# A change to a kernel

A Trainium2 kernel in raw Bass. Each change is traced through the code before it is run; then its result is given, and at the end why.

## The inputs

From the reference program:

~~~python
D_MODEL = 2048
BATCH = 1
SEQ = 256
DEPTH = 1
CTX_LEN = 256
GRID_W = 64
N_DIR = 2
MIX_WIDTH = D_MODEL
GLA_HEADS = 4
GLA_WIDTH = MIX_WIDTH // 2
GLA_DV = GLA_WIDTH // GLA_HEADS
GLA_DK = GLA_DV // 2
GLA_LR = 16
GLA_NORMALIZER = 16.0
MLSTM_HEADS = 4
MLSTM_WIDTH = MIX_WIDTH - GLA_WIDTH
MLSTM_DV = MLSTM_WIDTH // MLSTM_HEADS
MLSTM_DK = MLSTM_DV // 2
CHUNK = 64
D_FF = 128 * ((8 * D_MODEL // 3 + 127) // 128)
CONV_K = 3
EPS = 1e-6
PROJ_SIZES = (GLA_HEADS * GLA_DK, GLA_HEADS * GLA_DK, GLA_WIDTH, GLA_WIDTH, GLA_LR,
              MLSTM_HEADS * MLSTM_DK, MLSTM_HEADS * MLSTM_DK, MLSTM_WIDTH, MLSTM_WIDTH,
              N_DIR * 2 * MLSTM_HEADS)
PROJ_WIDTH = sum(PROJ_SIZES)
PROJ_SPLITS = tuple(int(s) for s in np.cumsum(PROJ_SIZES)[:-1])
DEPTH_2 = 2
PLE_DIM = 256
POOL_EXPAND = 2
E_POOL = POOL_EXPAND * D_MODEL
POOL_WINDOWS = (2, 4, 8, 16)
N_POOL_GROUPS = len(POOL_WINDOWS)
G_POOL = E_POOL // N_POOL_GROUPS
N_HEADS = D_MODEL // 128
V_DIM = 128
def setup_inputs(seed=0):
    out = dict(first_inputs(seed))
    for name, value in second_inputs(seed + 1).items():
        if name != "x":
            out[name + "_2"] = value
    return out
def setup_inputs(seed=0):
    import zlib
    import numpy as np
    out = dict(_drawn_inputs(seed))
    spreads = {}
    factors = {'mlstm_g_norm': 3.092,
     'conv_b': 8.0,
     'post_norm_2': 2.855,
     'pool_scale_2': 3.519,
     'mla_q_norm_2': 6.518,
     'mla_kv_norm_2': 4.033,
     'ple_norm_2': 23.098}
    for name, (base, spread) in spreads.items():
        noise = np.random.default_rng([zlib.crc32(name.encode()), seed]).standard_normal(out[name].shape)
        drawn = base * np.exp(spread * noise) if base else spread * noise
        out[name] = __import__('jax').numpy.asarray(drawn.astype(out[name].dtype))
    for name, factor in factors.items():
        out[name] = (out[name] * factor).astype(out[name].dtype)
    return out
~~~

## The kernel

This version passes the check below. Parts that the changes do not touch are left out, as marked.

~~~python
from contextlib import ExitStack
import numpy as np
import concourse.bass as bass
from concourse import mybir
F32 = mybir.dt.float32
F32R = mybir.dt.float32r
I32 = mybir.dt.int32
I8 = mybir.dt.int8
ALU = mybir.AluOpType
ACT = mybir.ActivationFunctionType
AX = mybir.AxisListType.X
P = 128
D = 2048
KD = D // P
T = 256
HEADS = 4
DK, DV = 128, 256
# ... lines 18 to 26 left out
SM_SCALE = (128 + 64) ** -0.5
LEVELS = (128, 64, 32, 16, 8, 4, 2, 1)
BLOCKS = 16
# ... lines 30 to 38 left out
BASE, COUNT, EVAC = {}, {}, {}
_s = _e = 0
for _n, _c, _v in PHASES:
    BASE[_n], COUNT[_n], EVAC[_n] = _s, _c, _e
# ... lines 43 to 57 left out
FILL = (16, 8, 4, 6, 6, 8, 48)
TWO_PI = (6.28125, 0.00193500518798828125, float(2 * np.pi - 6.28125 - 0.00193500518798828125))
# ... lines 60 to 72 stand in the diff
class Steps:
    def __init__(self, eng, sem, base=0):
        self.eng, self.sem, self.base, self.n = eng, sem, base, 0
    def start(self):
        self.eng.wait_ge(self.sem, self.base)
    def done(self, ins):
        ins.then_inc(self.sem, 1)
        self.n += 1
    def wait(self):
        if self.n:
            self.eng.wait_ge(self.sem, self.base + self.n)
def turns(eng, n, tail=0, lead=0):
    q = max((n - tail) // RING, 0)
    if q > lead + 1:
        for j in range(RING * lead):
            yield j // RING, j % RING
        with eng.Fori(lead, q) as i:
            for r in range(RING):
                yield i, r
    else:
        q = 0
    for j in range(RING * q, n):
        yield j // RING, j % RING
def build(nc, A, out):
    with ExitStack() as ctx:
        sems = {}
        def sem(name):
            if name not in sems:
                sems[name] = ctx.enter_context(nc.semaphore(name))
            return sems[name]
# ... lines 103 to 112 left out
        ones = at("ones", P, 68.75)
        ssq = at("ssq", T, 69.25)
        rs = at("rs", T, 70.25)
# ... lines 116 to 118 left out
        wk = lambda name, cols, kb, dt=F32, rows=P: at(name, cols, W0 + kb, dt, rows)
# ... lines 120 to 166 left out
        R = wk("R", KD * T, 134)
        tmpx = wk("tmpx", T, 118)
        tn = wk("tn", KD * T, 118)
# ... lines 170 to 172 left out
        acc = [wk("acc0", T, 122), wk("acc1", T, 123)]
        accb = [wk("accb0", T, 128), wk("accb1", T, 129)]
# ... lines 175 to 181 stand in the diff
        y2h, y2l = wk("y2h", 32 * T, 64, F32R), wk("y2l", 32 * T, 96, F32R)
        up = [wk("up0", UPW, 128), wk("up1", UPW, 129.0625)]
        ws = [wk("ws0", UPW, 130.125), wk("ws1", UPW, 131.1875)]
        pf = wk("pf", T, 132.25)
        gt = [wk("gt0", 2 * T, 128), wk("gt1", 2 * T, 130)]
        O = wk("O", KD * T, 0)
        ot = wk("ot", KD * T, 16)
        pj0 = wk("pj0", KD * T, 32)
# ... lines 190 to 196 stand in the diff
        kp = wk("kp", 2 * T, 26)
        cs = wk("cs", 2 * T, 28)
        sg2 = wk("sg2", 16 * T, 32)
        lath, latl = wk("lath", 8 * T, 48, F32R), wk("latl", 8 * T, 56, F32R)
        ssqk = wk("ssqk", T, 30)
        rsk = wk("rsk", T, 31)
# ... lines 203 to 209 left out
        tmpg = wk("tmpg", T, 53)
        s_ = [wk("s0", 384, 0), wk("s1", 384, 1.5)]
        p_ = [wk("p0", 384, 3), wk("p1", 384, 4.5)]
        pt = [wk("pt0", 384, 6), wk("pt1", 384, 7.5)]
# ... lines 214 to 217 left out
        pj1 = wk("pj1", KD * T, 16)
        ot1 = wk("ot1", KD * T, 32)
        fxh, fxl = wk("fxh", KD * T, 96, F32R), wk("fxl", KD * T, 112, F32R)
        pth1, ptl1, ptr1 = wk("pth1", 2 * T, 128, F32R), wk("ptl1", 2 * T, 130, F32R), wk("ptr1", 2 * T, 132)
        post = wk("post", T, 86, I32)
        ang = [wk(f"ang{i}", T, 87 + i) for i in range(4)]
        PS = [ctx.enter_context(nc.psum_tensor(f"ps{i}", [P, 512], F32)) for i in range(8)]
# ... lines 225 to 227 left out
        slot_used = sem("slot_used")
        evacuated = sem("evacuated")
        def v(name, j=0, n=1):
            return vec[:, bass.ds(VEC[name] + j, n)] if not isinstance(j, int) else \
                vec[:, VEC[name] + j:VEC[name] + j + n]
        def blk(t, j, n=1):
            return t[:, bass.ds(j * T, n * T)] if not isinstance(j, int) else t[:, j * T:(j + n) * T]
# ... lines 235 to 237 left out
        def where(phase, i, r):
            return BASE[phase] + RING * i + r
# ... lines 240 to 275 left out
        def _(act):
            def split(phase, i, r, ahead=2):
                t = where(phase, i, r) + ahead
                if isinstance(t, int) and t >= SLOTS:
                    return
                p = BASE[phase] + r + ahead
                if isinstance(i, int):
                    p += RING * i
                    i = 0
                act.wait_ge(raw_loaded[p % RING], 16 * (i + p // RING + 1 + loads_before(p) // RING))
                if not isinstance(t, int) or t >= 2:
                    act.wait_ge(slot_used, t - 1)
                for h in range(2):
                    c = slice(h * SLOT // 2, (h + 1) * SLOT // 2)
                    act.activation(HI[p % PAIR][:, c], RAW[p % RING][:, c], ACT.Copy).then_inc(hi_ready, 1)
            def round_hi(name, dst, src, quads=4, order=lambda q: q):
                for n in range(quads):
                    act.wait_ge(sem("operand_made"), reached("made", name, n + 1))
                    q = order(n)
                    act.activation(blk(dst, 4 * q, 4), blk(src, 4 * q, 4), ACT.Copy).then_inc(sem("operand_hi"), 1)
# ... lines 296 to 304 stand in the diff
                act.activation(mrows[n][:, :], PS[7][0:16, :], ACT.Copy).then_inc(sem("mod_rows"), 1)
            act.dma_start(vec[:, :], A["vec"]).then_inc(sem("vec_loaded"), 16)
            act.dma_start(eye[:, :], A["eye"]).then_inc(sem("eye_loaded"), 16)
            act.dma_start(xf[:, :], A["xt"]).then_inc(sem("x_loaded"), 16)
            for dst, name in ((lvl_words, "lvl"), (rep_sel, "rep_sel"), (sel_if, "sel_if"), (w_lr, "w_lr")):
                act.dma_start(dst[:, :], A[name]).then_inc(sem("tables_loaded"), 16)
            act.wait_ge(sem("vec_loaded"), 16)
            act.activation(csil[:, :], v("c2", 0, 2 * KD), ACT.Silu).then_inc(sem("c_act"), 1)
            act.wait_ge(sem("x_loaded"), 16)
            for s in range(2):
                act.activation(sq[s][:, :], blk(xf, KD * s, KD), ACT.Square).then_inc(sem("squares_ready"), 1)
# ... lines 316 to 378 left out
            for g in range(2):
                act.wait_ge(sem("gla_sum"), g + 1)
                act.activation(rgrp[:, g * 512:(g + 1) * 512], PS[4 + g][:, :], ACT.Sqrt, bias=v("eps"),
                               scale=1.0 / DV).then_inc(sem("gla_root"), 1)
# ... lines 383 to 401 left out
            for n in range(9):
# ... lines 403 to 413 left out
                if n >= 2 and d == 0:
# ... lines 415 to 417 left out
                    act.activation(rden[(h - 1) % 2][:, :], PS[7][:, 0:T], ACT.Sqrt, bias=v("eps"),
                                   scale=1.0 / DV).then_inc(sem("ml_root"), 1)
# ... lines 420 to 431 left out
            for i, r in turns(act, 2 * KF, lead=1):
# ... lines 433 to 435 left out
                if r % 2 == 0:
# ... lines 437 to 443 left out
                    act.activation(pad[b][:, :].rearrange("p (y x) -> p y x", x=66)[:, 1:1 + GRID_H, 1:1 + GRID_W],
                                   PS[r][:, 0:T].rearrange("p (y x) -> p y x", x=GRID_W), ACT.Copy).then_inc(sem("pad_ready"), 1)
                    act.activation(acc[b][:, :], PS[r][:, 0:T], ACT.Copy, scale=v("conv_w", 9 * j + 4)).then_inc(sem("gate_used"), 1)
                elif not first:
                    ff_hi(j - 1, 1 - b)
            ff_silu(KF - 1, 0)
            ff_hi(KF - 1, 0)
# ... lines 451 to 526 stand in the diff
                split("uq", s // 4, s % 4)
                act.wait_ge(slot_used, BASE["uq"] + s + 1)
                if s == 5:
                    act.wait_ge(sem("q_rot"), 1)
                for b in range(2):
                    dst = blk(qn, 4 * s + 2 * b, 2) if s < 4 else blk(qraw, 2 * b, 2)
                    ins = act.activation(dst, PS[2 * (s % 2) + b][:, :], ACT.Copy)
                ins.then_inc(evacuated, 1)
# ... lines 535 to 547 left out
            for n in range(NH + 2):
                if n < NH:
# ... lines 550 to 553 left out
                    for t, c in ((0, slice(0, P)), (1, slice(P, 3 * P))):
                        act.activation(p_[b][:, c], s_[b][:, c], ACT.Exp, bias=stat[:, 8 * n + t:8 * n + t + 1],
                                       scale=SM_SCALE, accum_out=stat[:, 8 * n + 2 + t:8 * n + 3 + t]).then_inc(sem("p_exp"), 1)
                if 1 <= n <= NH:
# ... lines 558 to 561 left out
                    act.activation(pt[h % 2][:, :], PS[4 + h % 2][:, 0:3 * P], ACT.Copy).then_inc(sem("pt_ready"), 1)
                if n >= 2:
# ... lines 564 to 579 stand in the diff
            own = Steps(dve, sem("vector_steps"))
            def split(phase, i, r, ahead=2):
                t = where(phase, i, r) + ahead
                if isinstance(t, int) and t >= SLOTS:
                    return
                p = BASE[phase] + r + ahead
                for h in range(2):
                    c = slice(h * SLOT // 2, (h + 1) * SLOT // 2)
                    dve.wait_ge(hi_ready, 2 * t + h + 1)
                    dve.tensor_tensor(LO[p % PAIR][:, c], RAW[p % RING][:, c], HI[p % PAIR][:, c].bitcast(F32),
                                      ALU.subtract).then_inc(lo_ready, 1)
            def recip(name, dst):
                dve.wait_ge(sem("norm_root"), reached("root", name, 1))
                own.done(dve.reciprocal(dst, dst))
                own.wait()
            def rest(name, q, hi, lo, src, at=None):
                dve.wait_ge(sem("operand_hi"), reached("hi", name, q + 1))
                q = q if at is None else at
                dve.tensor_tensor(blk(lo, 4 * q, 4), blk(src, 4 * q, 4), blk(hi, 4 * q, 4).bitcast(F32),
                                  ALU.subtract).then_inc(sem("operand_rest"), 1)
            def normed(name, src, gain, dst, hi, lo, inv=None, shift=None, quads=4):
                for q in range(quads + 1):
                    if q < quads:
                        for b in range(4 * q, 4 * q + 4):
                            ins = dve.scalar_tensor_tensor(blk(dst, b), blk(src, b), gain(b),
                                                           (inv(b) if inv else rs)[:, :], ALU.mult, ALU.mult)
                            if shift:
                                own.done(ins)
                        if shift:
                            own.wait()
                            for b in range(4 * q, 4 * q + 4):
                                ins = dve.tensor_scalar(blk(dst, b), blk(dst, b), shift(b), None, ALU.add)
                        ins.then_inc(sem("operand_made"), 1)
                    if q:
                        rest(name, q - 1, hi, lo, dst)
            def accumulate(st, src, tmp, total=ssq):
                st.start()
# ... lines 617 to 622 stand in the diff
                                  ALU.add).then_inc(sem("ssq_ready"), 1)
            def clear_ssq():
                own.done(dve.memset(ssq[:, :], 0.0))
                own.wait()
            dve.memset(ones[:, :], 1.0).then_inc(sem("ones_ready"), 1)
            own.done(dve.memset(cwin[:, :], 0.0))
            own.wait()
# ... lines 630 to 634 left out
                dve.wait_ge(sem("squares_ready"), reached("squares", "n1", s + 1))
                dve.tensor_reduce(ssqx[:, s * T:(s + 1) * T], sq[s][:, :].rearrange("p (k t) -> p t k", t=T), AX,
                                  ALU.add).then_inc(sem("ssq_ready"), 1)
# ... lines 638 to 681 left out
            for n in range(8):
                step = 1 if n < 4 else -1
                for s, dst in ((0, cumx), (1, cumc)):
                    src = loga[:, n * 512 + s * T:n * 512 + (s + 1) * T][:, ::step]
# ... lines 686 to 781 left out
            for n in range(9):
# ... lines 783 to 798 left out
                if n >= 1:
# ... lines 800 to 811 left out
                    n2 = PS[4 + d][:, :].rearrange("p (a t) -> p a t", t=T)
# ... lines 813 to 842 left out
                accumulate(Steps(dve, sem("square_steps"), reached("steps", "n2") + 2 * u), blk(R, u), tmpx)
# ... lines 844 to 890 left out
            for i, r in turns(dve, KF):
                split("down", i, r)
            dve.wait_ge(slot_used, BASE["down"] + KF)
            for b in range(KD):
                ins = dve.scalar_tensor_tensor(blk(R, b), PS[b // 2][:, (b % 2) * T:(b % 2 + 1) * T],
# ... lines 896 to 923 stand in the diff
                            st.done(dve.tensor_tensor(dst[:, 16:UPW], src[:, 16:UPW], src[:, 16 - lag:UPW - lag], ALU.add))
                            st.wait()
                            src = dst
                        st.done(dve.tensor_tensor(src[:, 16:32], src[:, 16:32], v("corr", 16 * g, 16), ALU.mult))
                        st.wait()
                        dve.scalar_tensor_tensor(pf[:, :], src[:, 16:UPW], 1.0 / WINDOWS[g], up[r % 2][:, 16:UPW],
                                                 ALU.mult, ALU.subtract).then_inc(sem("pool_made"), 1)
                        dve.wait_ge(sem("pool_hi"), u + 1)
                        dve.tensor_tensor(blk(pl, u), pf[:, :], blk(ph, u).bitcast(F32), ALU.subtract).then_inc(sem("pool_x"), 1)
# ... lines 933 to 939 stand in the diff
                dve.wait_ge(slot_used, where("group", i, r) + 1)
                dve.wait_ge(sem("y2_x"), s)
                for a in range(2):
                    ins = dve.scalar_tensor_tensor(gt[r % 2][:, a * T:(a + 1) * T], PS[r % 2][:, a * T:(a + 1) * T],
                                                   vec[:, bass.ds(2 * s + (VEC["pscale"] + a), 1)], blk(sg, 2 * s + a),
                                                   ALU.mult, ALU.mult)
                ins.then_inc(evacuated, 1)
# ... lines 947 to 989 stand in the diff
            own.done(dve.tensor_scalar(ang[0][:, :], ang[2][:, :], v("invf"), None, ALU.mult))
            own.wait()
            own.done(dve.tensor_scalar(ang[3][:, :], ang[0][:, :], float(1 / (2 * np.pi)), None, ALU.mult))
            own.wait()
            own.done(dve.tensor_scalar(ang[3][:, :], ang[3][:, :], 12582912.0, None, ALU.add))
            own.wait()
            own.done(dve.tensor_scalar(ang[3][:, :], ang[3][:, :], -12582912.0, None, ALU.add))
            own.wait()
            for part in TWO_PI:
                own.done(dve.scalar_tensor_tensor(ang[0][:, :], ang[3][:, :], -part, ang[0][:, :], ALU.mult, ALU.add))
                own.wait()
            own.done(dve.tensor_scalar(ang[0][:, :], ang[0][:, :], 3.1415925, -3.1415925, ALU.min, ALU.max))
# ... lines 1002 to 1008 stand in the diff
                cos, sin = cs[:, 0:T], cs[:, T:2 * T]
                own.wait()
                for n, (a, c) in enumerate(((x1, cos), (x2, sin), (x2, cos), (x1, sin))):
                    own.done(dve.tensor_tensor(rt[n][:, :], a, c, ALU.mult))
                own.wait()
                own.done(dve.tensor_tensor(d1, rt[0][:, :], rt[1][:, :], ALU.subtract))
                ins = dve.tensor_tensor(d2, rt[2][:, :], rt[3][:, :], ALU.add)
# ... lines 1016 to 1021 stand in the diff
                    accumulate(Steps(dve, sem("square_steps"), reached("steps", "q") + 2 * j), blk(ql, j), rt[3], ssq if j < 4 else ssqk)
                if j == 9:
# ... lines 1024 to 1033 stand in the diff
                if s >= 4:
                    dve.wait_ge(evacuated, EVAC["uq"] + s + 1)
                    for a in range(2):
                        m = 2 * (s - 4) + a
                        rotate(blk(qp, m), blk(qp, 4 + m), blk(qraw, 2 * a), blk(qraw, 2 * a + 1), a and "q_rot")
            for name in ("uk", "uv"):
# ... lines 1040 to 1045 stand in the diff
                    c = 8 * n
                    dve.wait_ge(sem("scores_done"), n + 1)
                    if n >= 2:
                        dve.wait_ge(sem("p_exp"), 2 * (n - 1))
                    dve.tensor_tensor(s_[b][:, :], PS[b][:, 0:3 * P], maska[:, :], ALU.add).then_inc(sem("s_masked"), 1)
# ... lines 1051 to 1064 left out
                if 2 <= n <= NH + 1:
# ... lines 1066 to 1069 left out
                    dve.tensor_tensor(yt[h % 2][:, :], PS[2 + h % 2][:, 0:T], blk(sg2, h), ALU.mult).then_inc(sem("o_made"), 1)
                if n >= 3:
                    h = n - 3
# ... lines 1073 to 1088 stand in the diff
                kw = dict(skip_group_check=True)
                if swap:
                    pe.matmul(o, ah, wh, start=start, stop=False, **kw)
                    pe.matmul(o, ah, wl, start=False, stop=False, **kw)
                    return pe.matmul(o, al, wh, start=False, stop=stop, **kw)
                pe.matmul(o, wh, ah, start=start, stop=False, **kw)
                pe.matmul(o, wh, al, start=False, stop=False, **kw)
                return pe.matmul(o, wl, ah, start=False, stop=stop, **kw)
            def slot(phase, i, r, product, count=BLOCKS):
                s = where(phase, i, r)
                p = (BASE[phase] + r) % PAIR
                for n in range(count):
                    if n % (count // 2) == 0:
                        pe.wait_ge(lo_ready, 2 * s + n // (count // 2) + 1)
                    c = slice(n * SLOT // count, (n + 1) * SLOT // count)
                    ins = product(n, HI[p][:, c], LO[p][:, c])
# ... lines 1105 to 1112 stand in the diff
                u = 4 * i + r
                if not isinstance(u, int) or EVAC[phase] + u - 1 > 0:
                    pe.wait_ge(evacuated, EVAC[phase] + u - 1)
                out_block(phase, i, r, ah, al, r % 2, operand)
            def sum_squares(name, kind, o=None, src=None):
                done = dict(SHARED[kind])[name]
                pe.wait_ge(sem({"steps": "square_steps", "ssq": "ssq_ready"}[kind]), reached(kind, name, done))
# ... lines 1120 to 1125 stand in the diff
                ins = pe.matmul(PS[7][0:16, :], cwin[:, lo:lo + 16], RAW[place][:, n * 512:(n + 1) * 512], start=start, stop=stop,
                                skip_group_check=True)
# ... lines 1128 to 1146 left out
            pe.wait_ge(sem("ssq_ready"), reached("ssq", "n1", 2))
            pe.wait_ge(sem("ones_ready"), 1)
            pe.matmul(PS[2][:, :], ones[:, :], ssqx[:, :], start=True, stop=True).then_inc(sem("norm_sum"), 1)
# ... lines 1150 to 1158 left out
                        pe.wait_ge(sem("operand_rest"), reached("x", "x1", n // 2 + 2))
# ... lines 1160 to 1195 left out
            for d in range(2):
# ... lines 1197 to 1206 left out
                for g in range(2):
                    if d:
                        pe.wait_ge(sem("state_ready"), 2)
                    for h in (2 * g, 2 * g + 1):
                        for t in range(2):
                            ins = pe.matmul(PS[2 + g][:, (h % 2) * DV:(h % 2 + 1) * DV], kend_t[:, t * 512 + h * P:t * 512 + (h + 1) * P],
                                            V[:, (2 + t) * 2048 + h * DV:(2 + t) * 2048 + (h + 1) * DV], start=t == 0, stop=t == 1,
                                            skip_group_check=True)
# ... lines 1215 to 1339 left out
            def k_major(phase, ah, al):
# ... lines 1341 to 1348 left out
                        one(i, r, 4 * i + r)
# ... lines 1350 to 1359 stand in the diff
                pe.wait_ge(evacuated, EVAC["group"] + u - 1)
                slot("group", i, r, lambda n, h, l: mm3(
                    PS[r % 2][:, (n // 8) * T:(n // 8 + 1) * T], h, l, blk(ph, 8 * i + n % 8), blk(pl, 8 * i + n % 8),
# ... lines 1363 to 1386 stand in the diff
            pe.wait_ge(evacuated, EVAC["uq"])
            for name, n_slots, first in (("uq", 6, 0), ("uk", 4, 4)):
                for s in range(n_slots):
                    e = EVAC[name] + (s - 1)
                    pe.wait_ge(evacuated, e)
# ... lines 1392 to 1404 left out
            for n in range(NH + 2):
                if n < NH:
# ... lines 1407 to 1409 left out
                    for t in range(2):
# ... lines 1411 to 1413 left out
                        for a in range(2):
                            ins = pe.matmul(o, qp[row:row + 32, (4 * a + m) * T + t * P:(4 * a + m) * T + (t + 1) * P],
                                            kp[row:row + 32, a * T:a * T + (t + 1) * P], start=False, stop=a == 1,
                                            skip_group_check=True)
# ... lines 1418 to 1426 left out
                if n >= 2:
# ... lines 1428 to 1433 left out
                    pe.matmul(o[:, 0:P], va, w[:, 0:P], start=True, stop=True, skip_group_check=True)
                    pe.matmul(o[:, P:T], va, w[:, P:2 * P], start=True, stop=False, skip_group_check=True)
                    pe.matmul(o[:, P:T], vb, w[:, 2 * P:3 * P], start=False, stop=True,
                              skip_group_check=True).then_inc(sem("pv_done"), 1)
# ... lines 1438 to 1448 stand in the diff
def slots(w):
    b = blocks(w)
    n, _, kb, _ = b.shape
    per = BLOCKS // kb
    return b.reshape(n // per, per, P, kb, P).transpose(0, 2, 1, 3, 4).reshape(n // per, P, SLOT)
# ... lines 1454 to 1463 left out
def lay_out(x):
    A = {}
# ... lines 1466 to 1548 left out
~~~

## The check

Each version is built for the chip and then run in the instruction-level simulator with its race detector on. The run must end, and the outputs must be finite and agree with the reference within bounds. A version can fail by a data race, a semaphore race, a deadlock, NaN or inf, wrong values, a read of memory that it has not written, or a refusal by the build. The simulator fills memory that was never written with NaN and refuses most reads of bytes that still belong to an earlier tile.

## Change 1, to the kernel above

~~~diff
--- before.py
+++ after.py
@@ -60,13 +60,14 @@
 SHARED = {
     "sum": [(n, 1) for n in ("n1", "n2", "nf", "np", "post0", "ple0", "m", "q", "kv", "post1", "ple1")],
     "root": [(n, 1) for n in ("n1", "n2", "nf", "np", "post0", "ple0", "m", "q", "kv", "post1", "ple1")],
-    "ssq": [("n1", 2)] + [(n, 1) for n in ("nf", "np", "post0", "ple0", "ple1")],
+    "ssq": [("n1", 2)] + [(n, 1) for n in ("np", "ple0", "ple1")],
     "part": [(n, 4) for n in ("nf", "np", "ple0", "ple1")],
     "squares": [("n1", 2), ("nf", 4), ("np", 4), ("post0", 8), ("ple0", 4), ("ple1", 4)],
     "steps": [("n2", 32), ("m", 32), ("q", 8), ("kv", 8), ("post1", 32)],
 }
-for _k in ("made", "hi", "x"):
-    SHARED[_k] = [("x1", 8), ("y", 4), ("n2", 4), ("np", 4), ("ple0", 4), ("m", 4), ("lat", 2), ("ple1", 4)]
+SHARED["made"] = [("x1", 8), ("y", 4), ("n2", 4), ("lat", 2)]
+for _k in ("hi", "x"):
+    SHARED[_k] = [("x1", 8), ("y", 4), ("n2", 4), ("np", 4), ("ple0", 4), ("m", 16), ("lat", 2), ("ple1", 4)]
 def reached(kind, name, n=0):
     names = [a for a, _ in SHARED[kind]]
     return sum(c for _, c in SHARED[kind][:names.index(name)]) + n
@@ -175,7 +176,6 @@
         sil = [wk("sil0", T, 124), wk("sil1", T, 125)]
         ht = [wk("ht0", T, 126), wk("ht1", T, 127)]
         UPW = 16 + T
-        pnt = wk("pnt", KD * T, 64)
         xph, xpl = wk("xph", KD * T, 96, F32R), wk("xpl", KD * T, 112, F32R)
         ph, pl = wk("ph", 32 * T, 0, F32R), wk("pl", 32 * T, 32, F32R)
         sg = wk("sg", 32 * T, 64)
@@ -190,7 +190,7 @@
         pth0, ptl0, ptr0 = wk("pth0", 2 * T, 48, F32R), wk("ptl0", 2 * T, 50, F32R), wk("ptr0", 2 * T, 52)
         gxh, gxl = wk("gxh", KD * T, 64, F32R), wk("gxl", KD * T, 80, F32R)
         sgt = [wk("sgt0", T, 54), wk("sgt1", T, 55)]
-        mnt = wk("mnt", KD * T, 0)
+        rsq = wk("rsq", T, 14.5)
         xmh, xml = wk("xmh", KD * T, 96, F32R), wk("xml", KD * T, 112, F32R)
         ql = wk("ql", 8 * T, 16)
         kpr = wk("kpr", 2 * T, 24)
@@ -296,9 +296,13 @@
             def root(name, dst, src, n):
                 act.wait_ge(sem("norm_sum"), reached("sum", name, 1))
                 act.activation(dst, src, ACT.Sqrt, bias=v("eps"), scale=1.0 / n).then_inc(sem("norm_root"), 1)
-            def square(name, dst, src, quads=4):
-                for q in range(quads):
+            def square(name, dst, src, gain=None, hi=None):
+                for q in range(4):
                     act.wait_ge(sem("part_ready"), reached("part", name, q + 1))
+                    if hi:
+                        for b in range(4 * q, 4 * q + 4):
+                            ins = act.activation(blk(hi, b), blk(src, b), ACT.Copy, scale=v(gain, b))
+                        ins.then_inc(sem("operand_hi"), 1)
                     act.activation(blk(dst, 4 * q, 4), blk(src, 4 * q, 4), ACT.Square).then_inc(sem("squares_ready"), 1)
             def mod_rows(n):
                 act.wait_ge(mod_used, ROUND * (n + 1))
@@ -451,76 +455,77 @@
             for i, r in turns(act, KF):
                 split("down", i, r)
             square("nf", tn, R)
-            root("nf", rs[:, :], PS[2][:, 0:T], D)
-            square("np", tn, R)
+            root("nf", rs[:, :], PS[0][:, 0:T], D)
+            square("np", tn, R, "pre0", xph)
             root("np", rs[:, :], PS[2][:, 0:T], D)
-            round_hi("np", xph, pnt)
             for g in range(4):
                 with act.Fori(2 * g, 2 * g + 2) as i:
                     for r in range(4):
                         split("pool_in", i, r)
                         u = 4 * i + r
-                        act.wait_ge(slot_used, where("pool_in", i, r) + 1)
-                        if g == 0 and r == 0:
-                            act.wait_ge(sem("ups_zeroed"), 1)
-                        act.activation(up[r % 2][:, 16:UPW], PS[r % 2][:, 0:T], ACT.Copy).then_inc(evacuated, 1)
                         act.wait_ge(sem("pool_made"), u + 1)
                         act.activation(blk(ph, u), pf[:, :], ACT.Copy).then_inc(sem("pool_hi"), 1)
             with act.Fori(8, 16) as i:
                 for r in range(4):
                     split("pool_in", i, r)
-                    act.wait_ge(slot_used, where("pool_in", i, r) + 1)
-                    act.activation(blk(sg, 4 * i + (r - 32)), PS[r % 2][:, 0:T], ACT.Silu).then_inc(evacuated, 1)
+                    act.wait_ge(evacuated, EVAC["pool_in"] + (4 * i + (r + 1)))
+                    act.activation(blk(sg, 4 * i + (r - 32)), blk(sg, 4 * i + (r - 32)), ACT.Silu).then_inc(sem("sg_ready"), 1)
             for i, r in turns(act, 16):
                 split("group", i, r)
                 s = 4 * i + r
                 act.wait_ge(evacuated, EVAC["group"] + s + 1)
                 act.activation(blk(y2h, 2 * s, 2), gt[r % 2][:, :], ACT.Copy).then_inc(sem("y2_hi"), 1)
+            def p_operand(tag, ptr, pth):
+                act.dma_start(ptr[:, :], A["pt"][:, tag * 2 * T:(tag + 1) * 2 * T]).then_inc(sem(f"p{tag}_loaded"), 16)
+                act.wait_ge(sem(f"p{tag}_loaded"), 16)
+                act.activation(pth[:, :], ptr[:, :], ACT.Copy).then_inc(sem(f"p{tag}_hi"), 1)
+            def proj(tag, pj, s):
+                split(f"proj{tag}", 0, s)
+                act.wait_ge(slot_used, BASE[f"proj{tag}"] + s + 1)
+                for b in range(4):
+                    ins = act.activation(blk(pj, 8 * s + 2 * b, 2), PS[4 + b][:, :], ACT.Copy)
+                ins.then_inc(evacuated, 1)
+            def after_block(tag, pj, squares, hi):
+                proj(tag, pj, 0)
+                root(f"post{tag}", rs[:, :], PS[2][:, 0:T], D)
+                proj(tag, pj, 1)
+                square(f"ple{tag}", squares, R, f"ple{tag}", hi)
+                root(f"ple{tag}", rs[:, :], PS[2][:, 0:T], D)
+            def gate(tag, tail=0):
+                name = f"plegate{tag}"
+                for i, r in turns(act, 16, tail, lead=1):
+                    u = 4 * i + r
+                    split(name, i, r)
+                    act.wait_ge(evacuated, EVAC[name] + u + 1)
+                    act.activation(sgt[r % 2][:, :], sgt[r % 2][:, :], ACT.Sigmoid).then_inc(sem(f"gate{tag}_ready"), 1)
+                    if tag == 0 and (not isinstance(u, int) or u):
+                        gated_hi(u - 1)
+                if tag == 0:
+                    gated_hi(KD - 1)
+            def gated_hi(u):
+                act.wait_ge(sem("gate0_used"), u + 2)
+                act.activation(blk(xmh, u), blk(R, u), ACT.Copy, scale=v("pre1", u)).then_inc(sem("operand_hi"), 1)
+            act.wait_ge(slot_used, BASE["pool_out"])
+            p_operand(0, ptr0, pth0)
             for i, r in turns(act, 32):
                 split("pool_out", i, r)
             for b in range(8):
                 act.wait_ge(sem("O_copied"), b + 1)
-                act.activation(blk(ot, 2 * b, 2), blk(O, 2 * b, 2), ACT.Square).then_inc(sem("squares_ready"), 1)
-            def p_operand(tag, ptr, pth):
-                act.dma_start(ptr[:, :], A["pt"][:, tag * 2 * T:(tag + 1) * 2 * T]).then_inc(sem(f"p{tag}_loaded"), 16)
-                act.wait_ge(sem(f"p{tag}_loaded"), 16)
-                act.activation(pth[:, :], ptr[:, :], ACT.Copy).then_inc(sem(f"p{tag}_hi"), 1)
-            def proj(tag, pj):
-                for s in range(2):
-                    split(f"proj{tag}", 0, s)
-                    act.wait_ge(slot_used, BASE[f"proj{tag}"] + s + 1)
-                    for b in range(4):
-                        ins = act.activation(blk(pj, 8 * s + 2 * b, 2), PS[4 + b][:, :], ACT.Copy)
-                    ins.then_inc(evacuated, 1)
-            def gate(tag, tail=0):
-                name = f"plegate{tag}"
-                for i, r in turns(act, 16, tail):
-                    split(name, i, r)
-                    act.wait_ge(slot_used, where(name, i, r) + 1)
-                    act.wait_ge(sem(f"gate{tag}_used"), 4 * i + r)
-                    act.activation(sgt[r % 2][:, :], PS[r % 2][:, 0:T], ACT.Sigmoid).then_inc(evacuated, 1)
-            p_operand(0, ptr0, pth0)
-            proj(0, pj0)
-            root("post0", rs[:, :], PS[2][:, 0:T], D)
-            square("ple0", ot, R)
-            root("ple0", rs[:, :], PS[2][:, 0:T], D)
-            round_hi("ple0", gxh, ot)
+                c = 2 * ((b + 4) % 8)
+                act.activation(blk(ot, c, 2), blk(O, c, 2), ACT.Square).then_inc(sem("squares_ready"), 1)
+            after_block(0, pj0, ot, gxh)
             gate(0)
             act.dma_start(post[:, :], A["pos"]).then_inc(sem("pos_loaded"), 16)
             root("m", rs[:, :], PS[2][:, 0:T], D)
-            round_hi("m", xmh, mnt)
             act.wait_ge(sem("ang_ready"), 1)
             act.activation(cs[:, T:2 * T], ang[0][:, :], ACT.Sin).then_inc(sem("rope_cs"), 1)
             act.activation(cs[:, 0:T], ang[1][:, :], ACT.Sin, bias=v("halfpi"), scale=-1.0).then_inc(sem("rope_cs"), 1)
-            for j in range(10):
+            for j in range(26):
                 split("mla_in", j // 4, j % 4)
-                act.wait_ge(slot_used, BASE["mla_in"] + j + 1)
-                act.activation(blk(ql, j) if j < 8 else blk(kpr, j - 8), PS[j % 2][:, 0:T], ACT.Copy).then_inc(evacuated, 1)
-            for j in range(10, 26):
-                split("mla_in", j // 4, j % 4)
-                act.wait_ge(slot_used, BASE["mla_in"] + j + 1)
-                act.activation(blk(sg2, j - 10), PS[j % 2][:, 0:T], ACT.Silu).then_inc(evacuated, 1)
-            root("q", rs[:, :], PS[2][:, 0:T], 512)
+                if j >= 10:
+                    act.wait_ge(evacuated, EVAC["mla_in"] + j + 1)
+                    act.activation(blk(sg2, j - 10), blk(sg2, j - 10), ACT.Silu).then_inc(sem("sg2_ready"), 1)
+            root("q", rsq[:, :], PS[2][:, 0:T], 512)
             root("kv", rsk[:, :], PS[3][:, 0:T], 512)
             round_hi("lat", lath, ql, 2)
             for s in range(6):
@@ -564,16 +569,12 @@
                     h = n - 2
                     act.wait_ge(sem("o_made"), h + 1)
                     act.activation(blk(y3h, h), yt[h % 2][:, :], ACT.Copy).then_inc(sem("y3_hi"), 1)
+            p_operand(1, ptr1, pth1)
             for i, r in turns(act, 16):
                 split("mla_out", i, r)
                 act.wait_ge(slot_used, where("mla_out", i, r) + 1)
                 act.activation(blk(O, 4 * i + r), PS[r % 2][:, 0:T], ACT.Copy).then_inc(evacuated, 1)
-            p_operand(1, ptr1, pth1)
-            proj(1, pj1)
-            root("post1", rs[:, :], PS[2][:, 0:T], D)
-            square("ple1", ot1, R)
-            root("ple1", rs[:, :], PS[2][:, 0:T], D)
-            round_hi("ple1", fxh, ot1)
+            after_block(1, pj1, ot1, fxh)
             gate(1, tail=4)
         @block.vector
         def _(dve):
@@ -617,6 +618,12 @@
                 st.done(dve.tensor_tensor(tmp[:, :], src, src, ALU.mult))
                 st.wait()
                 st.done(dve.tensor_tensor(total[:, :], total[:, :], tmp[:, :], ALU.add))
+            def gained_rest(name, q, src, gain, hi, lo):
+                dve.wait_ge(sem("operand_hi"), reached("hi", name, q + 1))
+                for b in range(4 * q, 4 * q + 4):
+                    ins = dve.scalar_tensor_tensor(blk(lo, b), blk(src, b), v(gain, b), blk(hi, b).bitcast(F32),
+                                                   ALU.mult, ALU.subtract)
+                ins.then_inc(sem("operand_rest"), 1)
             def add_squares(name, src, count=4):
                 dve.wait_ge(sem("squares_ready"), reached("squares", name, count))
                 dve.tensor_reduce(ssq[:, :], src[:, 0:KD * T].rearrange("p (k t) -> p t k", t=T), AX,
@@ -896,28 +903,30 @@
                                                mods[:, 160 + 2 * b:161 + 2 * b], blk(R, b), ALU.mult, ALU.add)
                 if b % 4 == 3:
                     ins.then_inc(sem("part_ready"), 1)
-            add_squares("nf", tn)
             recip("nf", rs[:, :])
-            for b in range(KD):
-                ins = dve.scalar_tensor_tensor(blk(R, b), blk(R, b), v("gfin", b), rs[:, :], ALU.mult, ALU.mult)
-                if b % 4 == 3:
+            for q in range(5):
+                if q < 4:
+                    for b in range(4 * q, 4 * q + 4):
+                        ins = dve.scalar_tensor_tensor(blk(R, b), blk(R, b), v("gfin", b), rs[:, :], ALU.mult, ALU.mult)
                     ins.then_inc(sem("part_ready"), 1)
+                if q:
+                    gained_rest("np", q - 1, R, "pre0", xph, xpl)
             add_squares("np", tn)
-            recip("np", rs[:, :])
-            dve.wait_ge(sem("part_ready"), reached("part", "np", 4))
-            normed("np", R, lambda b: v("pre0", b), pnt, xph, xpl)
             for t in (up[0], up[1], ws[0]):
                 own.done(dve.memset(t[:, :], 0.0))
             dve.memset(ws[1][:, :], 0.0).then_inc(sem("ups_zeroed"), 1)
             dve.wait_ge(sem("ups_zeroed"), 1)
+            recip("np", rs[:, :])
             for g in range(4):
                 with dve.Fori(2 * g, 2 * g + 2) as i:
                     for r in range(4):
                         split("pool_in", i, r)
                         u = 4 * i + r
                         st = Steps(dve, sem("window_steps"), 8 * sum(range(2, g + 2)) + (g + 2) * (u - 8 * g))
+                        dve.wait_ge(slot_used, where("pool_in", i, r) + 1)
+                        dve.wait_ge(sem("pool_x"), u)
+                        dve.tensor_tensor(up[r % 2][:, 16:UPW], PS[r % 2][:, 0:T], rs[:, :], ALU.mult).then_inc(evacuated, 1)
                         dve.wait_ge(evacuated, EVAC["pool_in"] + u + 1)
-                        dve.wait_ge(sem("pool_x"), u)
                         src = up[r % 2]
                         for l in range(g + 1):
                             dst, lag = ws[l % 2], 1 << l
@@ -933,7 +942,9 @@
             with dve.Fori(8, 16) as i:
                 for r in range(4):
                     split("pool_in", i, r)
-            dve.wait_ge(evacuated, EVAC["group"])
+                    dve.wait_ge(slot_used, where("pool_in", i, r) + 1)
+                    dve.tensor_tensor(blk(sg, 4 * i + (r - 32)), PS[r % 2][:, 0:T], rs[:, :], ALU.mult).then_inc(evacuated, 1)
+            dve.wait_ge(sem("sg_ready"), 32)
             for i, r in turns(dve, 16):
                 split("group", i, r)
                 s = 4 * i + r
@@ -947,43 +958,61 @@
                 dve.wait_ge(sem("y2_hi"), s + 1)
                 dve.tensor_tensor(blk(y2l, 2 * s, 2), gt[r % 2][:, :], blk(y2h, 2 * s, 2).bitcast(F32),
                                   ALU.subtract).then_inc(sem("y2_x"), 1)
+            def p_rest(tag, ptr, pth, ptl):
+                dve.wait_ge(sem(f"p{tag}_hi"), 1)
+                dve.tensor_tensor(ptl[:, :], ptr[:, :], pth[:, :].bitcast(F32), ALU.subtract).then_inc(sem(f"p{tag}_x"), 1)
+            def after_block(tag, squares, xh_, xl_):
+                split(f"proj{tag}", 0, 0)
+                recip(f"post{tag}", rs[:, :])
+                for q in range(5):
+                    if q < 4:
+                        for b in range(4 * q, 4 * q + 4):
+                            own.done(dve.scalar_tensor_tensor(blk(O, b), blk(O, b), v(f"post{tag}", b), rs[:, :], ALU.mult, ALU.mult))
+                        own.wait()
+                        dve.tensor_tensor(blk(R, 4 * q, 4), blk(R, 4 * q, 4), blk(O, 4 * q, 4), ALU.add).then_inc(sem("part_ready"), 1)
+                    if q:
+                        gained_rest(f"ple{tag}", q - 1, R, f"ple{tag}", xh_, xl_)
+                add_squares(f"ple{tag}", squares)
+                split(f"proj{tag}", 0, 1)
+                recip(f"ple{tag}", rs[:, :])
+            def gated(tag, pj, tail=0):
+                dve.memset(ssq[:, :], 0.0).then_inc(sem(f"gate{tag}_used"), 1)
+                dve.wait_ge(sem(f"gate{tag}_used"), 1)
+                def finish(u, b):
+                    dve.wait_ge(sem(f"gate{tag}_ready"), u + 1)
+                    dve.tensor_tensor(sgt[b][:, :], sgt[b][:, :], blk(pj, u), ALU.mult).then_inc(sem(f"gate{tag}_mult"), 1)
+                    dve.wait_ge(sem(f"gate{tag}_mult"), u + 1)
+                    dve.tensor_tensor(blk(R, u), blk(R, u), sgt[b][:, :], ALU.add).then_inc(sem(f"gate{tag}_used"), 1)
+                    if tag == 0:
+                        dve.wait_ge(sem(f"gate{tag}_used"), u + 2)
+                        accumulate(Steps(dve, sem("square_steps"), reached("steps", "m") + 2 * u), blk(R, u), tmpg)
+                def next_rest(u):
+                    dve.wait_ge(sem("operand_hi"), reached("hi", "m", 1) + u)
+                    dve.scalar_tensor_tensor(blk(xml, u), blk(R, u), v("pre1", u), blk(xmh, u).bitcast(F32),
+                                             ALU.mult, ALU.subtract).then_inc(sem("operand_rest"), 1)
+                for i, r in turns(dve, 16, tail, lead=1):
+                    split(f"plegate{tag}", i, r)
+                    u = 4 * i + r
+                    dve.wait_ge(slot_used, where(f"plegate{tag}", i, r) + 1)
+                    if not isinstance(u, int) or u >= 2:
+                        dve.wait_ge(sem(f"gate{tag}_used"), u)
+                    dve.tensor_tensor(sgt[r % 2][:, :], PS[r % 2][:, 0:T], rs[:, :], ALU.mult).then_inc(evacuated, 1)
+                    if not isinstance(u, int) or u >= 1:
+                        finish(u - 1, (r + 1) % 2)
+                    if tag == 0 and (not isinstance(u, int) or u >= 2):
+                        next_rest(u - 2)
+                finish(KD - 1, 1)
+                if tag == 0:
+                    next_rest(KD - 2)
+                    next_rest(KD - 1)
+            p_rest(0, ptr0, pth0, ptl0)
             for i, r in turns(dve, 32):
                 split("pool_out", i, r)
             dve.wait_ge(slot_used, BASE["pool_out"] + 32)
-            for b in range(8):
+            for b in (4, 5, 6, 7, 0, 1, 2, 3):
                 dve.tensor_copy(blk(O, 2 * b, 2), PS[b][:, :]).then_inc(sem("O_copied"), 1)
-            add_squares("post0", ot, 8)
-            def p_rest(tag, ptr, pth, ptl):
-                dve.wait_ge(sem(f"p{tag}_hi"), 1)
-                dve.tensor_tensor(ptl[:, :], ptr[:, :], pth[:, :].bitcast(F32), ALU.subtract).then_inc(sem(f"p{tag}_x"), 1)
-            def after_block(tag, o_t, xh_, xl_):
-                recip(f"post{tag}", rs[:, :])
-                for q in range(4):
-                    for b in range(4 * q, 4 * q + 4):
-                        own.done(dve.scalar_tensor_tensor(blk(O, b), blk(O, b), v(f"post{tag}", b), rs[:, :], ALU.mult, ALU.mult))
-                    own.wait()
-                    dve.tensor_tensor(blk(R, 4 * q, 4), blk(R, 4 * q, 4), blk(O, 4 * q, 4), ALU.add).then_inc(sem("part_ready"), 1)
-                add_squares(f"ple{tag}", o_t)
-                recip(f"ple{tag}", rs[:, :])
-                normed(f"ple{tag}", R, lambda b: v(f"ple{tag}", b), o_t, xh_, xl_)
-            def gated(tag, pj, per, tail=0):
-                dve.memset(ssq[:, :], 0.0).then_inc(sem(f"gate{tag}_used"), 1)
-                dve.wait_ge(sem(f"gate{tag}_used"), 1)
-                for i, r in turns(dve, 16, tail):
-                    split(f"plegate{tag}", i, r)
-                    u = 4 * i + r
-                    dve.wait_ge(evacuated, EVAC[f"plegate{tag}"] + u + 1)
-                    dve.tensor_tensor(sgt[r % 2][:, :], sgt[r % 2][:, :], blk(pj, u), ALU.mult).then_inc(sem(f"gate{tag}_mult"), 1)
-                    dve.wait_ge(sem(f"gate{tag}_mult"), u + 1)
-                    dve.tensor_tensor(blk(R, u), blk(R, u), sgt[r % 2][:, :], ALU.add).then_inc(sem(f"gate{tag}_used"), 1)
-                    if per:
-                        dve.wait_ge(sem(f"gate{tag}_used"), u + 2)
-                        accumulate(Steps(dve, sem("square_steps"), reached("steps", "m") + 2 * u), blk(R, u), tmpg)
-            p_rest(0, ptr0, pth0, ptl0)
-            for s in range(2):
-                split("proj0", 0, s)
             after_block(0, ot, gxh, gxl)
-            gated(0, pj0, 2)
+            gated(0, pj0)
             dve.wait_ge(sem("pos_loaded"), 16)
             own.done(dve.tensor_copy(ang[2][:, :], post[:, :]))
             own.wait()
@@ -1002,7 +1031,6 @@
             own.wait()
             dve.scalar_tensor_tensor(ang[1][:, :], ang[0][:, :], -1.0, ang[0][:, :], ALU.mult, ALU.max).then_inc(sem("ang_ready"), 1)
             recip("m", rs[:, :])
-            normed("m", R, lambda b: v("pre1", b), mnt, xmh, xml)
             own.done(dve.memset(ssqk[:, :], 0.0))
             clear_ssq()
             def rotate(d1, d2, x1, x2, signal=None):
@@ -1016,6 +1044,9 @@
                 ins.then_inc(sem(signal), 1) if signal else own.done(ins)
             for j in range(26):
                 split("mla_in", j // 4, j % 4)
+                dst = blk(ql, j) if j < 8 else blk(kpr, j - 8) if j < 10 else blk(sg2, j - 10)
+                dve.wait_ge(slot_used, BASE["mla_in"] + j + 1)
+                dve.tensor_tensor(dst, PS[j % 2][:, 0:T], rs[:, :], ALU.mult).then_inc(evacuated, 1)
                 if j < 10:
                     dve.wait_ge(evacuated, EVAC["mla_in"] + j + 1)
                 if j < 8:
@@ -1024,10 +1055,10 @@
                     dve.wait_ge(sem("rope_cs"), 2)
                     dve.wait_ge(sem("square_steps"), reached("steps", "kv", 8))
                     rotate(kp[:, 0:T], kp[:, T:2 * T], kpr[:, 0:T], kpr[:, T:2 * T])
-            recip("q", rs[:, :])
+            recip("q", rsq[:, :])
             recip("kv", rsk[:, :])
             normed("lat", ql, lambda b: v("q_norm", b) if b < 4 else v("kv_norm", b - 4), ql, lath, latl,
-                   inv=lambda b: rs if b < 4 else rsk, quads=2)
+                   inv=lambda b: rsq if b < 4 else rsk, quads=2)
             dve.wait_ge(sem("operand_rest"), reached("x", "lat", 2))
             for s in range(6):
                 split("uq", s // 4, s % 4)
@@ -1040,6 +1071,7 @@
                 for s in range(4):
                     split(name, 0, s)
             dve.wait_ge(sem("maska_loaded"), 16)
+            dve.wait_ge(sem("sg2_ready"), 16)
             for n in range(NH + 3):
                 if n < NH:
                     b = n % 2
@@ -1073,16 +1105,14 @@
                     dve.wait_ge(sem("y3_hi"), h + 1)
                     dve.tensor_tensor(blk(y3l, h), yt[h % 2][:, :], blk(y3h, h).bitcast(F32), ALU.subtract).then_inc(sem("y3_x"), 1)
             clear_ssq()
+            p_rest(1, ptr1, pth1, ptl1)
             for i, r in turns(dve, 16):
                 split("mla_out", i, r)
                 u = 4 * i + r
                 dve.wait_ge(evacuated, EVAC["mla_out"] + u + 1)
                 accumulate(Steps(dve, sem("square_steps"), reached("steps", "post1") + 2 * u), blk(O, u), tmpq)
-            p_rest(1, ptr1, pth1, ptl1)
-            for s in range(2):
-                split("proj1", 0, s)
             after_block(1, ot1, fxh, fxl)
-            gated(1, pj1, 0, tail=4)
+            gated(1, pj1, tail=4)
         @block.tensor
         def _(pe):
             def mm3(o, wh, wl, ah, al, start, stop, swap=False):
@@ -1105,8 +1135,11 @@
                 ins.then_inc(slot_used, 1)
             def out_block(phase, i, r, ah, al, bank, operand=None):
                 def product(n, h, l):
-                    if operand and n % 4 == 0 and isinstance(i, int) and i + r == 0:
-                        pe.wait_ge(sem("operand_rest"), reached("x", operand, n // 4 + 1))
+                    if operand and isinstance(i, int) and i + r == 0:
+                        if operand == "m":
+                            pe.wait_ge(sem("operand_rest"), reached("x", operand, n + 1))
+                        elif n % 4 == 0:
+                            pe.wait_ge(sem("operand_rest"), reached("x", operand, n // 4 + 1))
                     return mm3(PS[bank][:, 0:T], h, l, blk(ah, n), blk(al, n), n == 0, n == 15)
                 slot(phase, i, r, product)
             def out_major(phase, i, r, ah, al, operand=None):
@@ -1120,6 +1153,13 @@
                 src = ssq[:, :] if src is None else src
                 o = PS[2][:, 0:T] if o is None else o
                 pe.matmul(o, ones[:, :], src, start=True, stop=True, skip_group_check=True).then_inc(sem("norm_sum"), 1)
+            def add_squares(name, src, o, quads=4):
+                per = dict(SHARED["squares"])[name] // quads
+                for q in range(quads):
+                    pe.wait_ge(sem("squares_ready"), reached("squares", name, per * (q + 1)))
+                    for b in range(KD // quads * q, KD // quads * (q + 1)):
+                        ins = pe.matmul(o, ones[:, :], blk(src, b), start=b == 0, stop=b == KD - 1, skip_group_check=True)
+                ins.then_inc(sem("norm_sum"), 1)
             def mod_block(u, n, place, g, start=False, stop=False):
                 k = 4 * (u % 4) + n
                 lo = k * MW + 2 * (MGROUPS - 1 - g)
@@ -1350,10 +1390,11 @@
                 for u in range(4 * n, COUNT[phase]):
                     one(n, u % 4, u)
             k_major("down", hh, hl)
-            sum_squares("nf", "ssq")
-            sum_squares("np", "ssq")
+            add_squares("nf", tn, PS[0][:, 0:T])
             for i, r in turns(pe, 64, lead=1):
                 out_major("pool_in", i, r, xph, xpl, "np")
+                if isinstance(i, int) and i + r == 0:
+                    sum_squares("np", "ssq")
             pe.wait_ge(sem("pool_x"), 32)
             for i, r in turns(pe, 16):
                 u = 4 * i + r
@@ -1363,24 +1404,28 @@
                     n % 8 == 0, n % 8 == 7))
             pe.wait_ge(sem("y2_x"), 16)
             k_major("pool_out", y2h, y2l)
-            def proj(tag, pth, ptl):
-                pe.wait_ge(sem(f"p{tag}_x"), 1)
-                for s in range(2):
-                    if s:
-                        pe.wait_ge(evacuated, EVAC[f"proj{tag}"] + 1)
-                    slot(f"proj{tag}", 0, s, lambda n, h, l: mm3(
-                        PS[4 + n // 4][:, (n // 2 % 2) * T:(n // 2 % 2 + 1) * T], h, l, blk(pth, n % 2), blk(ptl, n % 2),
-                        n % 2 == 0, n % 2 == 1))
+            def proj(tag, pth, ptl, s):
+                if s:
+                    pe.wait_ge(evacuated, EVAC[f"proj{tag}"] + 1)
+                slot(f"proj{tag}", 0, s, lambda n, h, l: mm3(
+                    PS[4 + n // 4][:, (n // 2 % 2) * T:(n // 2 % 2 + 1) * T], h, l, blk(pth, n % 2), blk(ptl, n % 2),
+                    n % 2 == 0, n % 2 == 1))
+            def gate(tag, gh, gl, tail=0):
+                for i, r in turns(pe, 16, tail, lead=1):
+                    out_major(f"plegate{tag}", i, r, gh, gl, f"ple{tag}")
+                    if isinstance(i, int) and i + r == 0:
+                        sum_squares(f"ple{tag}", "ssq")
+            pe.wait_ge(sem("p0_x"), 1)
+            pe.wait_ge(sem("O_copied"), 4)
+            proj(0, pth0, ptl0, 0)
             pe.wait_ge(sem("O_copied"), 8)
-            pe.wait_ge(sem("squares_ready"), reached("squares", "post0", 8))
-            proj(0, pth0, ptl0)
-            sum_squares("post0", "ssq")
-            sum_squares("ple0", "ssq")
-            for i, r in turns(pe, 16, lead=1):
-                out_major("plegate0", i, r, gxh, gxl, "ple0")
-            sum_squares("m", "steps")
+            add_squares("post0", ot, PS[2][:, 0:T], 1)
+            proj(0, pth0, ptl0, 1)
+            gate(0, gxh, gxl)
             for j in range(26):
                 out_major("mla_in", j // 4, j % 4, xmh, xml, "m")
+                if j == 0:
+                    sum_squares("m", "steps")
             sum_squares("q", "steps")
             sum_squares("kv", "steps", PS[3][:, 0:T], ssqk[:, :])
             pe.wait_ge(sem("operand_rest"), reached("x", "lat", 2))
@@ -1438,11 +1483,11 @@
             pe.wait_ge(sem("y3_x"), 16)
             for i, r in turns(pe, 16):
                 out_major("mla_out", i, r, y3h, y3l)
-            proj(1, pth1, ptl1)
+            pe.wait_ge(sem("p1_x"), 1)
+            proj(1, pth1, ptl1, 0)
             sum_squares("post1", "steps")
-            sum_squares("ple1", "ssq")
-            for i, r in turns(pe, 16, tail=4, lead=1):
-                out_major("plegate1", i, r, fxh, fxl, "ple1")
+            proj(1, pth1, ptl1, 1)
+            gate(1, fxh, fxl, tail=4)
 def blocks(w, outs=None):
     k, n = w.shape
     return w.reshape(k // P, P, n // P, P).transpose(2, 1, 0, 3)
~~~

### Trace

1. The hunks, in the diff's order:
- `SHARED`: "ssq" loses nf and post0, "made" loses four names, "m" counts 16 in hi/x.
- `pnt` and `mnt` go; `rsq` appears at work offset 14.5.
- ACT `square` gains a gain-scaled copy into a `hi` buffer.
- ACT: nf root from PS[0], np copies into `xph`, evacuations given to DVE, `after_block`, `gate`, earlier `p_operand`, in-place Silu and Sigmoid.
- DVE: `gained_rest`, the np interleave, scaling by `rs` at evacuation, `gated` skewed by one trip, O copies in order 4..7, 0..3, `rsq`, `sg2_ready`.
- PE: per-block waits for "m", `add_squares` by ones-matmul, sums placed after a first slot, proj split in two.

2. Does the nf sum in PS[0] collide with DVE still reading down's banks? DVE reads `PS[b // 2]` and increments `part_ready` at b=3, after banks 0 and 1. ACT squares quad 0 after that, and PE waits `squares_ready` before its first matmul into PS[0]. DVE is then in banks 2 and up. ACT's nf root reads PS[0] long before pool_in slot 0, which needs the np operand. No conflict.

3. Does ACT's np square overwrite `tn` while PE still sums nf? `part_ready` for np follows `recip("nf")`, which follows norm_root, which follows norm_sum on PE's last nf matmul. Ordered.

4. Can np deadlock? PE runs pool_in slot 0, needing the four `operand_rest` increments that `gained_rest` supplies and LO from the down splits. It then runs `sum_squares("np")`, needing `ssq_ready`, which DVE issues before `recip("np")`. There is no cycle.

5. Which bytes does the new np interleave touch? KD*T = 16*256 = 4096 fp32 = 16 KiB.
- `tn = wk("tn", KD * T, 118)` covers 118 to 134.
- `xph` at 96 covers 96 to 112.
- `xpl` at 112 covers 112 to 128.

So `xpl` and `tn` share 118 to 128: `xpl` blocks 6..15 are the bytes of `tn` blocks 0..9. In the old order, `add_squares("np", tn)` and `recip` finished before `normed` wrote `xpl`.

6. The new order, run by hand on DVE:
- q=0: gains R blocks 0..3, part_ready.
- q=1: gains 4..7, then `gained_rest` quad 0 writes `xpl` 112..116.
- q=2: quad 1 writes 116..120.
- q=3: quad 2 writes 120..124.
- q=4: quad 3 writes 124..128.
- Then `add_squares("np", tn)` reduces 118..134.

ACT meanwhile puts squares in 118..122, 122..126, 126..130 and 130..134. Could ACT's squares collide with those writes? Quad 1 of the rest waits operand_hi for quad 1, issued after ACT's square of quad 0, so that in-order producer is behind it. Quad 2 reaches 124 and waits hi of quad 2, after square 1, which ends at 126. Quad 3 reaches 128 and waits hi of quad 3, after square 2, which ends at 130. The ACT writes therefore precede the overlapping DVE writes, and no later square touches those bytes.

7. What then separates DVE's writes from its own reduction? The reduction's only wait is `dve.wait_ge(sem("squares_ready"), reached("squares", name, count))`, incremented by ACT. ACT waits `part_ready`, which DVE raises before quad 3's rest. The rest signals `operand_rest`, which only PE waits on here. Quad 3 writes 124..128 and the next DVE instruction reads those bytes as `tn`, with nothing waiting for that write. The Trainium skill's VectorE page says the DRAIN does not make a same-engine read-after-write safe and that a semaphore is needed. The kernel's `own.done`/`own.wait` pairs follow that rule. This is an unordered write and read of the same SBUF bytes on every schedule.

8. What value follows, if the order held? `tn` blocks 0..9 would hold rounding remainders instead of squares. ssq would keep only 6 of 16 blocks, so rs would come out about sqrt(16/6) = 1.63 times too large. Both the window path and the Silu gate would take that factor. So wrong values stand behind the race.

9. The memsets of `up[0]` (128..129.06), `up[1]` and `ws` now follow the same reduction directly, while `tn` reaches 134. This is a same-engine write after read with no wait between; formerly `recip` stood there. The skill does not state this direction for DVE, so it adds only a lesser doubt.

10. Remaining places:
- proj0 slot 0 writes PS[4..7] after `O_copied` 4, and DVE copies banks 4..7 first. ACT's `c = 2 * ((b + 4) % 8)` follows that order.
- `ot` is rewritten for ple0 only after the post0 norm_sum. `ot` (16..32) does not overlap `gxh`/`gxl` (64..96), and `ot1` (32..48) does not overlap `fxh`/`fxl` (96..128), so the overlap of step 5 is peculiar to np.
- `p_operand(0)` writes 48..50 and 52..54, formerly `pl`, after `slot_used` reaches `BASE["pool_out"]`, when group is finished.
- In `gated`, `sgt` at trip u waits gate_used u: the memset plus finish 0..u-2. This frees the buffer.
- For "m", next_rest(u) waits for hi u+1, and PE waits n+1 per block. These agree with the count of 16.
- The occupants of 128..134 before `p_operand(1)` and of 14.5 for `rsq` are partly in left-out lines.

11. Forecast: the first fault met is in the np norm, where `gained_rest` writes `xpl` over bytes of `tn` and the reduction reads them with no wait on that write. It is certain on every schedule, and the race detector should report it before the outputs are compared. A refusal of another tile's bytes comes second, and wrong values third.

Verdict before the run: it fails with a data race (chance of passing: 4 in 100).

### Result

The version failed with a data race.

~~~text
RaceCondition: Single-core race (core 0)
READ(tn_125) without proper synchronization with prior op WRITE(xpl_141) which is DVE instruction #1292, but this READ is only synchronized with DVE instructions through #1291.
Prior Instruction I-4263 : DVE TensorScalarPtr wait:S[operand_hi]>=19 out=[dt.float32r@xpl_141_set+2048:[[4096, 128], [1, 256]]] in=[dt.float32@R_123_set+2048:[[4096, 128], [1, 256]], dt.float32@vec_57_set+626:[[823, 128], [1, 1]], dt.float32@xph_140_set+2048:[[4096, 128], [1, 256]]] op0=AluOpType.mult reverse0=False op1=AluOpType.subtract reverse1=False apply_transpose=False is_tensor_scalar_addr=False is_scalar_tensor_tensor=True is_tensor_tensor_scan=False negate_second_output=False 
Current Instruction I-4273 : DVE TensorReduce wait:S[squares_ready]>=10 out=[dt.float32@ssq_61_set:[[256, 128], [1, 256]]] in=[dt.float32@tn_125_set:[[4096, 128], [1, 256], [256, 16]]] op=AluOpType.add axis=AxisListType.X  update:S[ssq_ready]++1
~~~

## Trying a fix

Steps 5 to 7 already found this: the WRITE of `xpl_141` at +2048 (DVE #1292) is a `gained_rest` block 8, at 120 to 121, inside `tn_125` at 118 to 134. The TensorReduce with `squares_ready` >= 10 is `add_squares("np", tn)`. The np squares need bytes outside `xpl`.

~~~diff
--- before.py
+++ after.py
@@ -177,4 +177,5 @@
         ht = [wk("ht0", T, 126), wk("ht1", T, 127)]
         UPW = 16 + T
+        pnt = wk("pnt", KD * T, 64)
         xph, xpl = wk("xph", KD * T, 96, F32R), wk("xpl", KD * T, 112, F32R)
         ph, pl = wk("ph", 32 * T, 0, F32R), wk("pl", 32 * T, 32, F32R)
@@ -457,5 +458,5 @@
             square("nf", tn, R)
             root("nf", rs[:, :], PS[0][:, 0:T], D)
-            square("np", tn, R, "pre0", xph)
+            square("np", pnt, R, "pre0", xph)
             root("np", rs[:, :], PS[2][:, 0:T], D)
             for g in range(4):
@@ -912,5 +913,5 @@
                 if q:
                     gained_rest("np", q - 1, R, "pre0", xph, xpl)
-            add_squares("np", tn)
+            add_squares("np", pnt)
             for t in (up[0], up[1], ws[0]):
                 own.done(dve.memset(t[:, :], 0.0))
~~~

`pnt` at 64 to 80 meets neither `xph`, `xpl`, `R` nor the memsets of `up` and `ws`. Its next tenant `sg` comes after the np root. Down's operands are dead once `norm_sum` for nf fires. The nf squares stay in `tn`, read by PE before `xpl` is written. The chief risk is a second fault hidden later, likely in the earlier `p_operand(1)` or in `rsq` at 14.5, whose neighbours are left out. Chance of passing: 66 in 100.

The patched version passed the check.

The run confirms that the repair clears the race and that no second fault was hidden behind it in the simulator; the patched version was not run on a chip. The patch cures the fault and keeps the interleave of `gained_rest`, adding no wait. It gives up only the removal of the line for `pnt`, now a buffer of squares. The forecast's "likely" about `p_operand(1)` and `rsq` was a guess at left-out lines; no fault showed there. The printed lines show no other place to mend.

## Why change 1 failed

Same-engine order on VectorE does not make a read after a write safe: the reader needs a wait that covers the write, or an explicit drain between the two. The Trainium skill's VectorE page gives the first half of this rule and names a semaphore as a cure. The change put the `gained_rest` writes of `xpl` ahead of the reduction of `tn`, and the two buffers share 118 to 128. Before the change, `add_squares("np", tn)` and `recip` stood before `normed` wrote `xpl`, and `recip` waited for a root that follows the reduction. A chip would be harmed too: even in program order the reduction would sum remainders in `tn` blocks 0 to 9 (not run). A wait before the reduction would thus order the accesses but leave the sum wrong; the patch moves the squares to other bytes instead.

The trace in hindsight. The forecast was right. Steps 5 to 7 decided it: the overlap, then the reduction waiting only on `squares_ready`. Step 7 is narrower than the message: it names quad 3, while the reported write is the first of quad 2; both follow the last `part_ready`. Step 8's 6 of 16 blocks and factor 1.63 recount correctly but were not run. The lesser doubt of step 9, the `up` memsets after a read of `tn`, is absent in the patched version, whose reduction reads 64 to 80. The passing run supports, in the simulator only, the closings of step 10. Its remarks on earlier occupants of 128 to 134 and 14.5 rested on left-out lines.

To carry over. When a change moves a reduction behind the writes it used to precede, compare the byte ranges of its source with every buffer now written earlier. Where a write destroys data that the reduction still needs, no wait mends it: separate the bytes or keep the reduction first. Where the reduction is meant to read what was written, find a wait that covers the last of those writes, even on the same VectorE queue.
